# A change to a kernel

A Trainium2 kernel in Tile. Each change is traced through the code before it is run; then its result is given, and at the end why.

## The inputs

From the reference program:

~~~python
D_MODEL = 1024
BATCH = 1
SEQ = 1024
DEPTH = 2
N_MIXERS = 2
HEAD_DIM = 64
MIX_HEADS = 12
MEM_HEADS = 4
MIX_WIDTH = MIX_HEADS * HEAD_DIM
MEM_WIDTH = MEM_HEADS * HEAD_DIM
MEM_TOKENS = 256
MLA_Q_RANK = 384
MLA_KV_RANK = 256
MLA_NOPE_DIM = 64
MLA_ROPE_DIM = 32
MLA_V_DIM = 64
MLA_QK_DIM = MLA_NOPE_DIM + MLA_ROPE_DIM
ROPE_BASE = 10000.0
Q_BLOCK = 128
RWKV_DECAY_RANK = 64
RWKV_A_RANK = 64
RWKV_GATE_RANK = 160
RWKV_GN_EPS = 64e-5
D_FF = 4 * D_MODEL
LN_EPS = 1e-5
RMS_EPS = 1e-6
ALPHA = (2.0 * DEPTH) ** 0.25
BETA = (8.0 * DEPTH) ** -0.25
N_MLA_LAYERS = (DEPTH + 1) // 2
N_RWKV_LAYERS = DEPTH // 2
MLA_IN_COLS = MLA_Q_RANK + MLA_KV_RANK + MLA_ROPE_DIM + MEM_WIDTH
RWKV_TM_COLS = 3 * MIX_WIDTH + RWKV_DECAY_RANK + RWKV_A_RANK + RWKV_GATE_RANK
RWKV_IN_COLS = RWKV_TM_COLS + MEM_WIDTH
kernel_name = "mla_rwkv7_interleaved_deepnorm_memory"
~~~

The reference program's inputs, by name, type and shape:

~~~text
x: float32 [1, 1024, 1024]
mem: float32 [1, 256, 1024]
positions: int32 [1, 1024]
mem_ln_g: float32 [1024]
mem_ln_b: float32 [1024]
w_mem_kv: float32 [1024, 512]
mla_w_in: float32 [1, 1024, 928]
mla_q_norm: float32 [1, 384]
mla_w_q_up: float32 [1, 384, 1152]
mla_kv_norm: float32 [1, 256]
mla_w_kv_up: float32 [1, 256, 1536]
rwkv_w_in: float32 [1, 1024, 2848]
rwkv_mu: float32 [1, 2592]
rwkv_w0: float32 [1, 768]
rwkv_w2: float32 [1, 64, 768]
rwkv_a0: float32 [1, 768]
rwkv_a2: float32 [1, 64, 768]
rwkv_g2: float32 [1, 160, 768]
rwkv_k_k: float32 [1, 768]
rwkv_k_a: float32 [1, 768]
rwkv_r_k: float32 [1, 12, 64]
rwkv_gn_g: float32 [1, 768]
rwkv_gn_b: float32 [1, 768]
w_out: float32 [2, 1024, 1024]
ln1_g: float32 [2, 1024]
ln1_b: float32 [2, 1024]
w_ff1: float32 [2, 1024, 4096]
w_ff2: float32 [2, 4096, 1024]
ln2_g: float32 [2, 1024]
ln2_b: float32 [2, 1024]
~~~

## The kernel

This version passes the check below. Parts that the changes do not touch are left out, as marked.

~~~python
import math
from contextlib import ExitStack
import numpy as np
import concourse.bass as bass
import concourse.tile as tile
from concourse import mybir
from concourse._compat import with_exitstack
F32 = mybir.dt.float32
F32R = mybir.dt.float32r
BF16 = mybir.dt.bfloat16
I32 = mybir.dt.int32
AF = mybir.ActivationFunctionType
ALU = mybir.AluOpType
AX = mybir.AxisListType
PSUM = bass.MemoryType.PSUM
DRAM = bass.MemoryType.DRAM
P = 128
T = 1024
D = 1024
KT = D // P
H = 512
NPAIR = 6
# ... lines 23 to 29 stand in the diff
QK_SCALE = 96.0 ** -0.5
MEM_SCALE = 64.0 ** -0.5
TWO_PI = 2.0 * math.pi
_COLS = {}
_n = 0
for _name, _w in [("qn", 3), ("kvn", 2), ("mu", 21), ("w0", 6), ("a0", 6), ("kk", 6), ("ka", 6),
                  ("rk", 6), ("gng", 12), ("gnb", 12), ("invf", 1), ("memg", 8), ("memb", 8),
                  ("lng", 24), ("lnb", 24)]:
    _COLS[_name] = _n
    _n += _w
NCOL = _n
def f32(ap):
    return ap.bitcast(F32)
class Halves:
    def __init__(self, *t):
        self.t = t
    def __getitem__(self, i):
# ... lines 47 to 51 left out
class Trunk:
    def __init__(self, ctx, tc, a, out):
        self.ctx, self.tc, self.nc, self.a, self.out = ctx, tc, tc.nc, a, out
        nc = self.nc
        pool = lambda name, bufs=1, **k: ctx.enter_context(tc.tile_pool(name=name, bufs=bufs, reuse_waits="tile", **k))
# ... lines 57 to 65 left out
        self.dp = ctx.enter_context(tc.tile_pool(name="scratch", bufs=1, space=DRAM))
# ... lines 67 to 71 left out
        self.ident = self.cst[:, 0:P]
        self.ones = self.cst[:, P : 2 * P]
        self.new_x()
    def pad(self, pool, n):
        pool.tile([P, n // 4], F32, name="pad", bufs=1)
    def x_tile(self, part, j, dt=F32R):
        return self.xp.tile([P, 4, T], dt, name=f"X{part}{j}", tag=f"X{part}{j}")
# ... lines 79 to 83 left out
    def load_split(self, src, shape, pool=None):
        nc = self.nc
        raw = self.raw()
        n = int(np.prod(shape))
        rv = raw[:, :n]
        if len(shape) == 2:
            rv = rv.rearrange("p (a b) -> p a b", a=shape[0])
        nc.sync.dma_start(rv, src)
        hi, lo = self.split_pair(pool)
        self.split(hi[:, :n], lo[:, :n], raw[:, :n])
        if len(shape) == 2:
            r = lambda t: t[:, :n].rearrange("p (a b) -> p a b", a=shape[0])
            return r(hi), r(lo)
        return hi[:, :n], lo[:, :n]
# ... lines 98 to 102 left out
    def more_weights(self, stack, name):
        wx = stack.enter_context(self.tc.tile_pool(name=name, bufs=2, reuse_waits="tile"))
        wy = stack.enter_context(self.tc.tile_pool(name=name + "r", bufs=1, reuse_waits="tile"))
# ... lines 106 to 112 left out
    def split(self, hi, lo, src):
        h = self.nc.scalar.copy(hi, src)
# ... lines 115 to 141 left out
    def last_layernorm(self, r, g, b, dst, st):
        nc = self.nc
        y, t = self.row_scale(r, st)
        for i, (c, q) in enumerate(((slice(0, H), nc.sync), (slice(H, D), nc.scalar))):
# ... lines 146 to 148 left out
    def row_scale(self, r, st=None):
        nc, sm = self.nc, self.sm
        small = lambda name: sm.tile([P, 2], F32, name=f"ln2_{name}", bufs=2)[:, 0:1]
        mv = sm.tile([P, 2, 2], F32, name="ln2_mv", bufs=2)[:, 0, :]
        halves = range(2 if st is None else 1)
        st = sm.tile([P, 2, 2, 6], F32, name="ln2_st", bufs=2)[:, 0] if st is None else st
# ... lines 155 to 167 left out
    def normalise2(self, r):
        nc, sm = self.nc, self.sm
        small = lambda name: sm.tile([P, 2], F32, name=f"ln2_{name}", bufs=2)
        st = sm.tile([P, 2, 2, 6], F32, name="ln2_st", bufs=2)
        mv = sm.tile([P, 2, 2], F32, name="ln2_mv", bufs=2)
# ... lines 173 to 189 left out
    def columns(self, r, q, psp, x, n, pin=lambda i: i, between=None):
        nc = self.nc
        for jj in range(2):
            ps = psp.tile([P, 2, 2 * P], F32, name="ps_tr", tag="tr")
            for j in range(2):
                k = 4 * q + 2 * jj + j
                for i in range(2):
                    pin(nc.tensor.transpose(ps[:, j, i * P : (i + 1) * P], r[:, i, k * P : (k + 1) * P], self.ident))
# ... lines 198 to 202 left out
    def to_T(self, r, tt, psp, n, pin=lambda i: i, between=None):
        cs = slice(tt * P, (tt + 2) * P)
# ... lines 205 to 208 left out
    def load_rows(self, pool, i, tag):
        t = pool.tile([P, D], F32, name=tag, tag=tag)
        self.nc.sync.dma_start(t, self.a["rows"][i : i + 1, :].broadcast_to([P, D]))
        return t
    def memory(self, mp, psum, mk, mv):
# ... lines 214 to 222 left out
        for t in range(2):
            self.normalise(mt[:, t, :])
            for q in range(2):
                ps = psum(("pt", "o")[q])
                for j in range(4):
                    nc.tensor.transpose(ps[:, j * P : (j + 1) * P], mt[:, t, (4 * q + j) * P : (4 * q + j + 1) * P], self.ident)
# ... lines 229 to 231 left out
                ks, ts_ = slice(4 * q, 4 * q + 4), slice(t * P, (t + 1) * P)
# ... lines 233 to 236 left out
        for u in range(4):
            wh, wl = self.load_split(a["w_mem_kv"].rearrange("(k p) f -> p k f", p=P)[:, 2 * u : 2 * u + 2, :], (2, 512))
            for kk in range(2):
                k = 2 * u + kk
                for m in range(2):
                    ms = slice(m * P, (m + 1) * P)
                    self.mm3(pk[m][:, :NM], wh[:, kk, ms], wl[:, kk, ms], mh[:, k, :], ml[:, k, :], k == 0, k == KT - 1)
                    self.mm3(pv[m][:, :NM], mh[:, k, ms], ml[:, k, ms], wh[:, kk, NM:], wl[:, kk, NM:], k == 0, k == KT - 1)
        for m in range(2):
            nc.scalar.copy(mk[0:64, 2 * m, :], pk[m][0:64, :NM])
            nc.scalar.copy(mk[64:P, 2 * m + 1, :], pk[m][64:P, :NM])
# ... lines 248 to 289 left out
    def fetch_o(self, kt, to=None, cs=slice(0, T)):
        to = kt if to is None else to
        raw = self.raw()[:, cs]
        self.nc.sync.dma_start(raw, self.o_d[kt * P : (kt + 1) * P, cs])
        self.split(self.Xh[:, to, cs], self.Xl[:, to, cs], raw)
    def rope_table(self, tb, pool):
        nc, a = self.nc, self.a
        R, C, S = slice(64, P), slice(64, 96), slice(96, P)
# ... lines 298 to 308 left out
        c2 = round((TWO_PI - c1) * 2.0 ** 21) / 2.0 ** 21
        c3 = TWO_PI - c1 - c2
# ... lines 311 to 319 left out
    def mla(self):
        nc, a, sm = self.nc, self.a, self.sm
        self.o_d = self.dp.tile([D, T], F32, name="o_d0")
        with ExitStack() as so:
            pool = lambda st, name, bufs=1, **k: st.enter_context(self.tc.tile_pool(name=f"at_{name}", bufs=bufs, reuse_waits="tile", **k))
# ... lines 325 to 333 left out
            with ExitStack() as s:
                self.more_weights(s, "wx_at")
                ip = pool(s, "in")
                tp = pool(s, "t", 2)
# ... lines 338 to 348 left out
                cmp_ = ip.tile([P, P], F32, name="cmp")
# ... lines 350 to 353 left out
                def sumsq(ps, h, off):
                    sq = tp.tile([P, H], F32, name="sq", tag="sq")
# ... lines 356 to 455 left out
            with ExitStack() as s:
                kp = pool(s, "k")
# ... lines 458 to 573 left out
    def rwkv(self, rows_src):
        nc, a, sm = self.nc, self.a, self.sm
        res_src = rows_src
        NC = QT // CH
# ... lines 578 to 582 left out
        with ExitStack() as so:
            pool = lambda st, name, bufs=1, **k: st.enter_context(self.tc.tile_pool(name=f"rw_{name}", bufs=bufs, reuse_waits="tile", **k))
# ... lines 585 to 598 left out
            def in_proj(w, h):
                hs = slice(h * H, (h + 1) * H)
                psms.append(psms.pop(0))
# ... lines 602 to 605 left out
            def shifted(ps, m, h, out, pr=None):
                pm = shp.tile([P, H], F32, name="pm", bufs=1)
                if pr is None:
                    pr = shp.tile([P, H + 1], F32, name="pr", bufs=2)
                    nc.scalar.copy(pr[:, 1:], ps)
                if h == 0:
                    nc.gpsimd.memset(pr[:, 0:1], 0.0)
                    carry[m] = sm.tile([P, 1], F32, name="carry", tag="carry", bufs=8)
# ... lines 614 to 618 left out
            def weights(m, pool=None):
                return self.load_split(w_in[:, :, m * P : (m + 1) * P], (8, P), pool)
            def project():
# ... lines 622 to 629 left out
                for m in range(2):
                    w = weights(3 + m)
                    for h in range(2):
                        t = rp.tile([P, H], F32, name="rkv_st")
                        nc.scalar.copy(t, in_proj(w, h))
# ... lines 635 to 638 left out
            def first_out():
                R = self.R = Halves(self.x_tile("h", 1, F32), self.x_tile("l", 1, F32))
                self.Xh, self.Xl = Halves(self.x_tile("h", 0)), Halves(self.x_tile("l", 0))
                for ks in ((0, 1), (2, 3)):
                    for k in ks:
                        self.fetch_o(k)
                    wo = [self.load_split(a["w_out"][1, k * P : (k + 1) * P, :], (1024,)) for k in ks]
                    for tt in range(KT):
                        if ks[0] == 0:
                            nc.sync.dma_start(R[:, tt, :], res_src[tt * P : (tt + 1) * P, :])
                        for nh in range(2):
                            self.out_part(psm, R, tt, nh, ks, wo, ks[0] == 0)
                            yield 1
                self.fetch_o(6, 0)
                self.fetch_o(7, 1)
            def remember():
# ... lines 655 to 663 left out
                def soft(n):
# ... lines 665 to 671 left out
                    nc.scalar.copy(pe, ps)
                    mx = sm.tile([P, 2], F32, name="mmx")
                    l = sm.tile([P, 2], F32, name="ml")
                    nc.vector.tensor_reduce(mx, pe, axis=AX.X, op=ALU.max)
# ... lines 676 to 679 left out
                    nc.vector.tensor_mul(pe, pe, l[:, :, None].broadcast_to([P, 2, NM]))
                def weigh(n):
# ... lines 682 to 684 left out
                    for j in range(4):
                        nc.tensor.transpose(pT[:, j, :], pe[:, j // 2, (j % 2) * P : (j % 2 + 1) * P], self.ident)
                    nc.scalar.copy(pt.rearrange("p a b -> p (a b)"), pT.rearrange("p a b -> p (a b)"))
# ... lines 688 to 692 left out
                    nc.scalar.copy(st[:, i * P : (i + 1) * P], po)
# ... lines 694 to 703 left out
            def fill(n):
                for _ in range(n):
                    if next(pieces, 0) == 0:
                        break
            with ExitStack() as s:
                ip = pool(s, "lora")
                tp = pool(s, "lt", 3)
                psms.append(pool(s, "psm2", 2, space=PSUM))
                psms.append(psms[-1])
# ... lines 713 to 716 left out
                full = lambda name, bufs=1: tp.tile([P, H], F32, name=name, bufs=bufs)
# ... lines 718 to 723 left out
                for i in range(2):
                    nc.sync.dma_start(gb[i], a["rows"][2 + i : 3 + i, :].broadcast_to([P, D]))
                def affine(t):
                    x = af.tile([P, D], F32, name="affx", tag="affx", bufs=2)
# ... lines 728 to 732 left out
                def low_rank():
                    with ExitStack() as st:
                        for ins in self.anchors:
                            st.enter_context(self.tc.issue_after(ins))
                        for i in (0, 1, 3):
                            w = Ws[i]
                            for g in range(0, P, 64 if i < 3 else 32):
                                e = g + (64 if i < 3 else 32)
                                if (g // (e - g)) % 2 == 0:
                                    nc.scalar.copy(w[g:e, :], wl[g:e, i, :])
                                else:
                                    nc.scalar.copy(wt[g:e, :], wl[g:e, i, :])
                                    nc.vector.tensor_sub(w[g:e, :], wl[g:e, i, :], f32(wt[g:e, :]))
                        self.split(Ws[2], Ws[4], wl[:, 2, :])
                for h, m in ((h, m) for h in range(2) for m in range(3)):
                    if h and m == 0:
                        low_rank()
                    hs = slice(h * H, (h + 1) * H)
# ... lines 751 to 758 left out
                    if m == 0:
                        for c, R, fn in (("w", slice(0, 64), AF.Tanh), ("a", slice(64, P), AF.Copy)):
# ... lines 761 to 768 left out
                    else:
# ... lines 770 to 772 left out
                        xt = tp.tile([P, H], F32R, name="xt", bufs=1)
                        nc.scalar.copy(Xg[0:64, hs], x2[0:64, :])
                        nc.scalar.copy(xt[64:P, :], x2[64:P, :])
                        nc.vector.tensor_sub(Xg[64:P, hs], x2[64:P, :], f32(xt[64:P, :]))
                for p in range(NPAIR):
                    pc = slice(p * P, (p + 1) * P)
                    for h in range(2):
                        hs = slice(h * H, (h + 1) * H)
                        for j, bias in enumerate(("w0", "a0", None)):
                            ps = psl.tile([P, H], F32, name="ps_l", tag="l")
                            st = tp.tile([P, H], F32, name="l_st", tag="l_st")
# ... lines 784 to 797 left out
                fill(12)
                psms[:] = [psm]
            with ExitStack() as s:
                kp = pool(s, "k")
                lp = pool(s, "ld", 2)
                tp = pool(s, "t")
                up = pool(s, "u", 2)
                psg = pool(s, "psg", 2, space=PSUM)
                psi = pool(s, "psi", 2, space=PSUM)
                psq = pool(s, "psq", 1, space=PSUM)
                psx = pool(s, "psx", 1, space=PSUM)
                A, B = slice(0, 64), slice(64, P)
                HD = ((A, 0), (B, 1))
                cm = kp.tile([P, 8, P], F32, name="cm")
                nc.sync.dma_start(cm.rearrange("p a b -> p (a b)"), a["consts"][:, 1664:2688])
                MM, blk = (cm[:, i, :] for i in (0, 2))
                M1, M2 = cm[:, 1, 0:CH], cm[:, 1, CH:P]
                selk = cm[:, 4:8, :]
                hsel = kp.tile([P, 2], F32, name="hsel")
                nc.sync.dma_start(hsel, a["consts"][:, 2688:2690])
                rm = kp.tile([P, QT], F32, name="rm")
                nc.vector.memset(rm, 1.0)
                nc.vector.memset(rm.rearrange("p (c t) -> p c t", t=CH)[:, :, 0:1], 0.0)
                cmp_ = kp.tile([P, P], F32, name="cmpk")
# ... lines 822 to 836 stand in the diff
                def prepare(n):
                    d = DU[n] = {}
                    gr, q = n // 4, n % 4
# ... lines 840 to 853 stand in the diff
                        nc.sync.dma_start(t, rkv_d[pa + u].rearrange("(j i) t -> i j t", i=P)[:, :, gs])
                        ld.append(t)
                        t = lp.tile([P, 2, QT], F32, name="sga")
                        nc.sync.dma_start(t, lo_d[pa + u].rearrange("(j i) t -> i j t", i=P)[:, 0:2, gs])
                        sa.append(t)
                    pk = psx.tile([P, 8], F32, name="ps_ss", tag="x")
                    for u in range(2):
                        sq = t1("sq")
                        nc.scalar.activation(sq, ld[u][:, 1, :], AF.Square, scale=self.col("kk", pa + u))
                        for t in range(2):
                            c = 4 * u + 2 * t
                            nc.tensor.matmul(pk[:, c : c + 2], sq[:, t * P : (t + 1) * P], hsel, start=True, stop=True)
                    ss = sm.tile([P, 8], F32, name="ss")
                    nc.vector.tensor_scalar(ss, pk, 1e-24, None, op0=ALU.max)
                    rs = self.rsqrt(ss, 8, "kk")
                    nc.vector.tensor_copy(cmp_[:, 0:8], rs)
                    pT = psx.tile([P, P], F32, name="ps_kT", tag="x")
                    nc.tensor.transpose(pT, cmp_, self.ident)
                    cT = tp.tile([P, P], F32, name="kT")
                    nc.scalar.copy(cT, pT)
                    pb = psx.tile([P, 2, QT], F32, name="ps_kb", tag="x")
                    for u in range(2):
                        for t in range(2):
                            nc.tensor.matmul(pb[:, u, t * P : (t + 1) * P], selk[:, 2 * u + t, :], cT, start=True, stop=True)
                    d["kk"] = []
                    for u in range(2):
                        kk = t1("kk", 2)
# ... lines 881 to 891 stand in the diff
                            nc.tensor.transpose(pv[:, u, t, :], ld[u][:, 2, t * P : (t + 1) * P], self.ident)
                    ev = W.rearrange("p u (w two) h i -> p u w two h i", two=2)
# ... lines 894 to 904 stand in the diff
                    nc.gpsimd.memset(pt[:, :, 0:1], 1.0)
                    nc.scalar.activation(pt[:, :, 1:], c3(L), AF.Exp, scale=-DECAY_C)
                    pi = t1("pi")
                    nc.scalar.activation(pi, L, AF.Exp, scale=DECAY_C)
# ... lines 909 to 951 stand in the diff
                    for t in range(1, 15):
                        w = 15 - t
                        tmp = up.tile([64, 56], F32, name="xtmp", bufs=1)[:, : t * w].rearrange("p (s w) -> p s w", s=t)
                        nc.gpsimd.tensor_mul(tmp, nb[:, t : t + 1, t + 1 :].broadcast_to([64, t, w]), xb[:, 0:t, t : t + 1].broadcast_to([64, t, w]))
                        nc.gpsimd.tensor_add(xb[:, 0:t, t + 1 :], xb[:, 0:t, t + 1 :], tmp)
# ... lines 957 to 962 stand in the diff
                    f2 = lambda t: t.rearrange("p c t -> p (c t)")
                    for M in (M1, M2):
                        for u in range(2):
                            XT = up.tile([P, NC, CH], F32, name="XT", bufs=1)
                            nc.vector.transpose(f2(XT), f2(X[:, u]))
                            pq = psi.tile([P, NC, CH], F32, name="ps_q", tag="i")
                            for c in range(NC):
                                for R, hd in HD:
                                    nc.tensor.matmul(pq[R, c, :], N[R, u, c, :], XT[R, c, :], start=True, stop=True)
                            Q = up.tile([P, NC, CH], F32, name="Q")
                            nc.vector.tensor_mul(Q, pq, M[:, None, :].broadcast_to([P, NC, CH]))
                            px = psi.tile([P, NC, CH], F32, name="ps_x", tag="i")
                            for c in range(NC):
                                for R, hd in HD:
                                    nc.tensor.matmul(px[R, c, :], Q[R, c, :], X[R, u, c, :], start=True, stop=True)
# ... lines 978 to 984 stand in the diff
                    U2 = range(2)
                    yq = psq.tile([P, 2, NC, CH], F32, name="ps_y", tag="y")
                    first = []
                    def tail(c):
                        for u in U2:
                            for R, hd in HD:
                                mm(yq[R, u, c, :], Rm[R, u, c, :], W[R, u, c, hd, :], start=False, stop=True, skip_group_check=True)
                    anchors.clear()
                    for c in range(NC):
                        more = c < NC - 1 or nW is not None
                        qt = psq.tile([P, 2, 3, CH], F32, name="ps_q", tag="q")
                        with ExitStack() as order:
                            for i, (u, R, hd) in enumerate((u, R, hd) for u in U2 for R, hd in HD):
                                m = mm(qt[R, u, 0, :], ark[:, u, c, hd, 0:64], W[:, u, c, hd, :], start=i < 2, stop=True, skip_group_check=True)
                                if i == 0:
                                    anchors.append(m.ins)
                                if i < 2:
                                    order.enter_context(self.tc.issue_after(m.ins))
                            if more:
                                for u in U2:
                                    for R, hd in HD:
                                        mm(qt[R, u, 2, :], self.ident[:, 64 * hd : 64 * hd + 64], W[:, u, c, hd, :], start=False, stop=False, skip_group_check=True)
                        Rs = up.tile([P, 2, CH], F32, name="Rs", bufs=1)
                        nc.vector.tensor_copy(Rs, qt[:, :, 0, :])
                        with ExitStack() as order:
                            for ins in first:
                                order.enter_context(self.tc.issue_after(ins))
                            for u in U2:
                                for R, hd in HD:
                                    i = mm(yq[R, u, c, :], ark[:, u, c, hd, 64:P], W[:, u, c, hd, :], start=len(first) < 2, stop=False, skip_group_check=True)
                                    if len(first) < 2:
                                        first.append(i.ins)
                                        order.enter_context(self.tc.issue_after(i.ins))
                        for u in U2:
                            for R, hd in HD:
                                mm(qt[R, u, 1, :], X[R, u, c, :], Rs[R, u, :], start=False, stop=True, skip_group_check=True)
                        if c:
                            tail(c - 1)
                        for R, hd in HD:
                            nc.vector.tensor_copy(W[R, :, c, hd, :], qt[R, :, 1, :])
                        if more:
                            for u in U2:
                                for R, hd in HD:
                                    mm(qt[R, u, 2, :], bkt[:, u, c, 64 * hd : 64 * hd + 64], W[:, u, c, hd, :], start=False, stop=True, skip_group_check=True)
                            for R, hd in HD:
                                dst = W[R, :, c + 1, hd, :] if c < NC - 1 else nW[R, :, 0, hd, :]
                                nc.vector.tensor_mul(dst, qt[R, :, 2, :], pC[R, :, c : c + 1].broadcast_to([64, 2, CH]))
                    tail(NC - 1)
                    nc.scalar.copy(yd.rearrange("p u c i -> p (u c i)"), yq.rearrange("p u c i -> p (u c i)"))
                def finish(n):
                    d = DU.pop(n)
                    pa, gs = d["pa"], d["gs"]
                    y8 = d["yd"].rearrange("p u c i -> p (u c) i")
                    gt = tp.tile([P, 2, QT], F32, name="gt")
# ... lines 1039 to 1041 left out
                    nc.vector.tensor_reduce(mn, y8, axis=AX.X, op=ALU.add)
                    nc.vector.tensor_scalar(mn, mn, 1.0 / CH, None, op0=ALU.mult)
                    nc.vector.tensor_sub(y8, y8, mn[:, :, None].broadcast_to([P, 8, CH]))
                    ysq = tp.tile([P, 8, CH], F32, name="ysq", tag="o")
                    nc.scalar.activation(ysq, y8, AF.Square)
                    nc.vector.tensor_reduce(vr, ysq, axis=AX.X, op=ALU.add)
                    nc.vector.tensor_scalar(vr, vr, 1.0 / CH, 64e-5, op0=ALU.mult, op1=ALU.add)
                    rs2 = self.rsqrt(vr, 8, "gn")
                    nc.vector.tensor_mul(y8, y8, rs2[:, :, None].broadcast_to([P, 8, CH]))
                    o = tp.tile([P, 2, QT], F32, name="o", tag="o")
                    po = psx.tile([P, 2, NC, CH], F32, name="ps_yo", tag="x")
                    for u in range(2):
                        for c in range(NC):
                            for R, hd in HD:
                                nc.tensor.matmul(po[R, u, c, :], d["yd"][R, u, c, :], self.ident[R, R], start=True, stop=True)
                    for u in range(2):
                        j = pa + u
                        nc.scalar.activation(c3(o[:, u, :]), po[:, u], AF.Identity, scale=self.col("gng", j), bias=self.col("gnb", j))
                    nc.vector.tensor_add(o, o, d["bv"])
                    nc.vector.tensor_mul(o, o, gt)
# ... lines 1062 to 1089 stand in the diff
        ps = psm.tile([P, H], F32, name="ps_o", tag="mm")
        for k, (wh, wl) in zip(ks, wo):
            self.mm3(ps, self.Xh[:, k, ts_], self.Xl[:, k, ts_], wh[:, ns], wl[:, ns], k == ks[0], k == ks[-1])
        if first:
            nc.vector.scalar_tensor_tensor(R[:, tt, ns], R[:, tt, ns], ALPHA, ps, op0=ALU.mult, op1=ALU.add)
        else:
            nc.vector.tensor_add(R[:, tt, ns], R[:, tt, ns], ps)
    def out_row(self, pso, R, tt, ks, wo, first):
        nc = self.nc
        ts_ = slice(tt * P, (tt + 1) * P)
        ps = pso.tile([P, D], F32, name="ps_o", tag="o2")
        for nh in range(2):
            ns = slice(nh * H, (nh + 1) * H)
            for k, (wh, wl) in zip(ks, wo):
                self.mm3(ps[:, ns], self.Xh[:, k, ts_], self.Xl[:, k, ts_], wh[:, ns], wl[:, ns], k == ks[0], k == ks[-1])
        if first:
            nc.vector.scalar_tensor_tensor(R[:, tt, :], R[:, tt, :], ALPHA, ps, op0=ALU.mult, op1=ALU.add)
        else:
            nc.vector.tensor_add(R[:, tt, :], R[:, tt, :], ps)
    def out_and_ff(self, layer, res_src, res_dst, last, R=None):
# ... lines 1110 to 1114 left out
        pool_of = lambda st: lambda name, bufs=1, **k: st.enter_context(self.tc.tile_pool(name=f"{name}{layer}", bufs=bufs, reuse_waits="tile", **k))
        wv = a["w_ff1"][layer].rearrange("(k p) f -> p k f", p=P)
        quad = lambda t: t.rearrange("p (a b) -> p a b", b=P)
        T0, T1 = slice(0, H), slice(H, T)
        with ExitStack() as s:
# ... lines 1120 to 1127 left out
            with ExitStack() as s1:
                pool = pool_of(s1)
                np_ = pool("nw")
                tp = pool("tb")
                new = lambda i, dt=F32R: np_.tile([P, 4, T], dt, name=f"N{i}", tag=f"N{i}")
                TB = [tp.tile([P, 4, 1024], F32R, name=f"TB{i}") for i in range(2)]
                blk = lambda t: t.rearrange("p a (b c) -> p (a b) c", c=H)
                T2, T3 = ([blk(TB[i][:, 2 * j : 2 * j + 2, :]) for i in range(2)] for j in range(2))
# ... lines 1136 to 1140 left out
                def products(ps, A, B, fresh):
                    for k in range(4):
                        for i, (x, y) in enumerate(((0, 0), (0, 1), (1, 0))):
                            yield nc.tensor.matmul(ps, A[x][:, k, :], B[y][:, k, :], start=fresh and k == 0 and i == 0,
                                                   stop=k == 3 and i == 2, skip_group_check=True)
                def ahead(p):
                    if not SR:
                        SR.append(region(0))
                    cq.append(slot(F32))
# ... lines 1150 to 1153 left out
                    we.append({"A11": [quad(t[:, 0:H]) for t in z], "A12": [quad(t[:, H:]) for t in z]})
                rawp = pool("traw1")
                eb = []
                def blocks(p, pool=None):
                    raw, w = [], {}
                    for j in range(2):
# ... lines 1160 to 1162 left out
                        raw.append(t)
# ... lines 1164 to 1168 left out
                    if p >= EARLY:
                        wb = [t.rearrange("p (k f) -> p k f", k=4) for t in self.split_pair()]
                        w["A12"], w["A22"] = ([t[:, :, c] for t in wb] for c in (slice(0, P), slice(P, 2 * P)))
                        self.split(wb[0], wb[1], raw[1])
                    else:
                        if p % 2 == 0:
                            eb.append(self.split_pair())
# ... lines 1176 to 1189 left out
                with ExitStack() as s2:
# ... lines 1191 to 1197 left out
                    span = lambda tt: (slice(tt * P, (tt + 2) * P), slice(tt % 4 * P, (tt % 4 + 2) * P), tt // 2 % 2)
                    rows_of = lambda tt: R.t[tt // 4][:, tt % 4 : tt % 4 + 2, :]
                    def norm(tt):
                        chain.append(self.normalise2(rows_of(tt)))
                        nc.sync.dma_start(n_d[tt * P : (tt + 2) * P, :].rearrange("(t p) d -> p t d", p=P), rows_of(tt))
                    def first_half(tt):
                        cs, es, i = span(tt)
                        norm(tt)
                        for q, K in enumerate((K0, K1)):
                            self.columns(rows_of(tt), q, pst, B0[q][i], 2 * layer)
                            split(K, cs, B0[q][i])
                    def second_half(tt, between):
                        cs, es, i = span(tt)
                        x0, x1, t = (xq.tile([P, 4, 2 * P], F32, name=n, tag=n, bufs=b) for n, b in (("x0", 2), ("x1", 1), ("xt", 1)))
                        for q, x in enumerate((x0, x1)):
                            self.columns(rows_of(tt), q, pst, x, 2 * layer, pin, between)
# ... lines 1214 to 1227 left out
                    if R is None:
# ... lines 1229 to 1233 left out
                        wo = []
                        for k in range(8):
                            to = (TB[k // 2][:, 2 * (k % 2), :], TB[k // 2][:, 2 * (k % 2) + 1, :]) if k < 4 else slot_pair() if k < 6 else self.split_pair()
                            wo.append(self.load_into(a["w_out"][layer, k * P : (k + 1) * P, :], *to))
                        for h in (0, 4):
                            for tt in range(h, h + 4):
                                self.out_row(pso, R, tt, range(4), wo, True)
                            for tt in range(h, h + 4):
                                self.out_row(pso, R, tt, range(4, 8), wo[4:], False)
# ... lines 1243 to 1247 left out
                    else:
                        K1 = new(0), new(1)
                        region = lambda i: self.x_tile("hl"[i], 1)
                        part, wo = [(6, 0), (7, 1), (4, 2), (5, 3)], self.wo
                        for k, _ in part[2:]:
                            wo.append(self.load_into(a["w_out"][layer, k * P : (k + 1) * P, :], *slot_pair()))
                        self.fetch_o(4, 2, slice(QT * 3, T))
                        self.fetch_o(5, 3, slice(QT * 3, T))
                        for tt in range(KT):
                            self.out_row(pso, R, tt, range(4), wo, False)
# ... lines 1258 to 1267 left out
                    def early():
                        for p in range(EARLY):
                            if p >= 2:
                                ahead(p)
                            c = cq[p][:, 0:H]
                            A, B = bank(psB, "ps_f"), bank(psA, "ps_f2")
                            yield from products(A, we[p]["A11"], B11, True)
                            nc.scalar.copy(c, A)
                            yield from products(B, we[p]["A12"], B21, True)
                            nc.vector.tensor_add(c, c, B)
                            As.append(A)
                            todo.append(p)
                    stream = early()
                    def fill(*counts):
                        def between(g):
                            for _, m in zip(range(counts[g]), stream):
                                pin(m)
                        return between
                    second_half(4, fill(0, 6, 6, 16))
                    rest = second_half(6, fill(0, 6, 6, 99))
                    SR.append(region(1))
# ... lines 1289 to 1295 left out
                T4 = [blk(t4p.tile([P, 2, 1024], F32R, name=f"T4{i}")) for i in range(2)]
                self.pad(t4p, 224)
                for i in range(2):
                    split(T4, slice(2 * i * P, 2 * (i + 1) * P), B0[1][i])
                cring = [cp[:, i, :] for i in range(2)] + [B0[1][i].rearrange("p a b -> p (a b)")[:, j * H : (j + 1) * H] for i in range(2) for j in range(2)]
                def product(ps, A, B, fresh):
                    for _ in products(ps, A, B, fresh):
                        pass
                def buffer():
                    cring.append(cring.pop(0))
# ... lines 1306 to 1313 left out
                def first(p, w):
                    A, B = bank(psB, "ps_f"), bank(psB, "ps_f2")
                    product(A, w["A11"], B11, True)
                    cq.append(slot(F32))
# ... lines 1318 to 1357 left out
                for p in range(NFF // 2):
                    w = blocks(p) if p else w0
                    A = As[p] if p < EARLY else first(p, w)
# ... lines 1361 to 1369 left out
    def second_product(self, layer, res_dst, last, n_d, h_rows, s, pool_of, pst, slot, cp):
# ... lines 1371 to 1373 left out
        N = NFF // 2
# ... lines 1375 to 1378 left out
        two = lambda t, n=2: t[:, : n * H].rearrange("p (n t) -> p n t", n=n)
        full = [[two(t[:, i + j, :]) for j in range(2)] for t in parts for i in (0, 2)]
        R = pool("res").tile([P, KT, D], F32, name="R")
# ... lines 1382 to 1384 left out
        D_ = lambda p, n: (ka if p < N // 2 else kb)[:, p % (N // 2) : p % (N // 2) + n, :]
        psx = pool("psx", 2, space=PSUM)
        X = [p.tile([P, H], F32, name="ps_y", tag=t) for p, t in ((psx, "x"), (psx, "x"), (pst, "tr"), (pst, "tr"))]
# ... lines 1388 to 1437 left out
        def fill(stream, n=6):
            def between(g):
                for _, m in zip(range(n), stream):
                    pin(m)
            return between
# ... lines 1443 to 1480 left out
        for p in steps:
# ... lines 1482 to 1485 left out
            A, B = operand(hidden(S2_, p), next(home)), operand(t22, next(home))
# ... lines 1487 to 1534 left out
        for i, p in enumerate(steps):
# ... lines 1536 to 1541 left out
            A, B = operand(hidden(A22_, p), z[0]), operand(D_(p, 2), z[1])
# ... lines 1543 to 1581 left out
def pack(inputs):
# ... lines 1583 to 1594 left out
    rkv = lambda m: [m[..., j * 768 + p * P : j * 768 + (p + 1) * P] for p in range(NPAIR) for j in range(3)]
# ... lines 1596 to 1629 left out
        for hd in range(2):
# ... lines 1631 to 1635 left out
    t1, t2 = w[:, 640:656], w[:, 656:672]
# ... lines 1637 to 1658 left out
def kernel(**inputs):
# ... lines 1660 to 1664 left out
    for name, v in packed.items():
        v = np.ascontiguousarray(v)
        arrays[f"in_{name}_dram"] = v
        args.append(nc.dram_tensor(f"in_{name}_dram", v.shape, mybir.dt.from_np(v.dtype), kind="ExternalInput").ap())
    args.append(nc.dram_tensor("out_0_dram", (T, D), F32, kind="ExternalOutput").ap())
# ... lines 1670 to 1673 left out
~~~

## The check

Each version is built for the chip and then run in the instruction-level simulator with its race detector on. The run must end, and the outputs must be finite and agree with the reference within bounds. A version can fail by a data race, a semaphore race, a deadlock, NaN or inf, wrong values, a read of memory that it has not written, or a refusal by the build. The simulator fills memory that was never written with NaN and refuses most reads of bytes that still belong to an earlier tile. Tile gives a tile its slot at its first write; tiles of one tag take their slots in the order in which the code first writes them, while other ready work may be reordered; a deadlock over slots is found when the kernel is built. The race detector takes semaphore waits and drains, with what follows from them, as order. Queue order serves between TensorE's matmuls and transposes, except in the row-tile case below; on another engine it does not order a compute instruction's write after an earlier compute instruction's read, whatever the distance. It also counts as data races, when nothing orders them, two engines on one PSUM bank and 32-partition quadrant, reads included; two matmuls from different row tiles of one tiling mode into one bank and quadrant; and two Pool instructions in which different Q7 cores both read or both write the same 16 partitions, the cores being counted from each operand's start partition. A wait on an engine's compute instruction covers its earlier compute instructions. Most reads of SBUF or PSUM bytes last written under another tensor's name are refused, padding included.

## Change 1, to the kernel above

~~~diff
--- before.py
+++ after.py
@@ -23,7 +23,7 @@
 NFF = 4096 // P
 NM = 256
 CH = 64
-FILL = (4, 4, 3, 4, 5, 3, 11, 9, 8, 9, 9, 0, 7)
+FILL = (4, 3, 4, 3, 4, 3, 11, 9, 7, 7, 7, 7, 7)
 QT = 256
 ALPHA = 4.0 ** 0.25
 DECAY_C = math.exp(-0.5)
@@ -822,15 +822,14 @@
                 self.pad(kp, 96)
                 self.pad(tp, 96)
                 ARK = [kp.tile([P, 2, NC, 2, P], F32, name=f"ARK{i}") for i in range(2)]
-                BKz = kp.tile([P, NC, 2, P], F32, name="BKz")
-                for t in [cmp_, BKz]:
-                    nc.gpsimd.memset(t, 0.0)
+                nc.gpsimd.memset(cmp_, 0.0)
+                nc.gpsimd.memset(ARK[0], 0.0)
                 PITCH = 16 * QT * 2 + 16
                 ND, XD = ([self.dp.tile([8, PITCH], F32, name=f"{c}{i}") for i in range(2)] for c in ("nd", "xd"))
                 rows_of = lambda t, hd: t.rearrange("a b -> (a b)")[4 * PITCH * hd : 4 * PITCH * hd + 64 * 512].rearrange("(s f) -> s f", f=512)
                 blocks_of = lambda t, h: t[h, 0 : 16 * 512].rearrange("(s u t) -> u s t", s=16, u=8)[:, :, 0:16]
                 for t in XD:
-                    nc.sync.dma_start(t.rearrange("a b -> (a b)").rearrange("(p f) -> p f", p=P), BKz.rearrange("p c h t -> p (c h t)")[:, 0 : PITCH // 16])
+                    nc.sync.dma_start(t.rearrange("a b -> (a b)").rearrange("(p f) -> p f", p=P), ARK[0].rearrange("p u c h t -> p (u c h t)")[:, 0 : PITCH // 16])
                 c3 = lambda t: t.rearrange("p (c t) -> p c t", t=CH)
                 t1 = lambda name, bufs=1, tag=None: tp.tile([P, QT], F32, name=name, tag=tag or name, bufs=bufs)
                 DU = {}
@@ -840,14 +839,9 @@
                     d["gs"] = gs = slice(q * QT, (q + 1) * QT)
                     d["pa"] = pa = 2 * gr
                     d["ark"] = ARK[n % 2]
-                    d["N"], d["R"] = (up.tile([P, 2, NC, CH], F32, name=c) for c in "NR")
+                    d["NR"] = up.tile([P, 2, NC, 2 * CH], F32, name="NR", bufs=3)
                     d["pC"] = up.tile([P, 2, NC], F32, name="pC", bufs=3)
-                    d["bv"] = up.tile([P, 2, QT], F32, name="bv")
-                    d["bkt"] = up.tile([P, 2, NC, P], F32, name="bkt")
-                    d["W"] = W = up.tile([P, 2, NC, 2, CH], F32, name="W")
-                    if q == 0:
-                        nc.gpsimd.memset(W[A, :, 0, 0, :], 0.0)
-                        nc.gpsimd.memset(W[B, :, 0, 1, :], 0.0)
+                    d["AR"], d["BK"], d["rkk"] = [], [], []
                     ld, sa = [], []
                     for u in range(2):
                         t = lp.tile([P, 3, QT], F32, name="rkv")
@@ -881,11 +875,39 @@
                         nc.vector.scalar_tensor_tensor(kk, ld[u][:, 1, :], self.col("kk", pa + u), pb[:, u, :], op0=ALU.mult, op1=ALU.mult)
                         d["kk"].append(kk)
                     d["ld"], d["sa"] = ld, sa
-                def products(n):
+                def early(n):
                     d = DU[n]
-                    ld, W = d["ld"], d["W"]
                     for u in range(2):
-                        unit(d, u, ld[u], d["sa"][u], d["kk"][u])
+                        decays(d, u, d["ld"][u], d["sa"][u], d["kk"][u])
+                    substitute(n)
+                def late(n):
+                    d = DU[n]
+                    ld = d["ld"]
+                    d["bv"] = up.tile([P, 2, QT], F32, name="bv")
+                    d["bkt"] = up.tile([P, 2, NC, P], F32, name="bkt")
+                    d["W"] = W = up.tile([P, 2, NC, 2, CH], F32, name="W")
+                    if n % 4 == 0:
+                        nc.gpsimd.memset(W[A, :, 0, 0, :], 0.0)
+                        nc.gpsimd.memset(W[B, :, 0, 1, :], 0.0)
+                    for u in range(2):
+                        ark, AR, BK = d["ark"][:, u], d["AR"][u], d["BK"][u]
+                        ga = psg.tile([P, NC, P], F32, name="ps_ga", tag="g")
+                        for c in range(NC):
+                            for R, hd in HD:
+                                nc.tensor.matmul(ga[HD[1 - hd][0], c, :], BK[R, c, 1, :], AR[R, c, :, :].rearrange("p h t -> p (h t)"), start=True, stop=True)
+                        for R, hd in HD:
+                            O = HD[1 - hd][0]
+                            nc.scalar.copy(ark[R, :, hd, :], AR[R].rearrange("p c h t -> p c (h t)"))
+                            nc.vector.tensor_mul(ark[O, :, hd, :], ga[O], MM[O, None, :].broadcast_to([64, NC, P]))
+                        pbk = psg.tile([P, NC, P], F32, name="ps_bk", tag="g")
+                        for c in range(NC):
+                            for j in range(2):
+                                for R, hd in HD:
+                                    nc.tensor.matmul(pbk[HD[(j + hd) % 2][0], c, R], BK[R, c, j, :], self.ident[R, R], start=True, stop=True)
+                        nc.scalar.copy(d["bkt"][:, u], pbk)
+                        pbv = psx.tile([P, QT], F32, name="ps_bv", tag="x")
+                        nc.tensor.matmul(pbv, blk, d["rkk"][u], start=True, stop=True)
+                        nc.vector.tensor_mul(d["bv"][:, u, :], pbv, ld[u][:, 2, :])
                     pv = psg.tile([P, 2, 2, P], F32, name="ps_vt", tag="g")
                     for u in range(2):
                         for t in range(2):
@@ -894,11 +916,10 @@
                     for e, R in ((0, A), (1, B)):
                         nc.scalar.copy(ev[B, :, :, e, 0, :], pv[R, :, :, 0:64])
                         nc.scalar.copy(ev[A, :, :, e, 1, :], pv[R, :, :, 64:P])
-                def unit(d, u, rkv, sga, kk):
+                def decays(d, u, rkv, sga, kk):
                     p = d["pa"] + u
-                    r, k, v = (rkv[:, j, :] for j in range(3))
+                    r, k = rkv[:, 0, :], rkv[:, 1, :]
                     sg, at = sga[:, 0, :], sga[:, 1, :]
-                    ark, Rm, Nm, bkz = d["ark"][:, u], d["R"][:, u], d["N"][:, u], BKz
                     L = t1("L")
                     nc.vector.tensor_tensor_scan(L, rm, sg, 0.0, op0=ALU.mult, op1=ALU.add)
                     pt = tp.tile([P, NC, CH + 1], F32, name="pt")
@@ -909,43 +930,31 @@
                     nc.scalar.copy(d["pC"][:, u, :], pt[:, :, CH])
                     tk = t1("tk")
                     nc.scalar.activation(tk, at, AF.Identity, scale=self.col("ka", p), bias=oka[:, p : p + 1])
-                    AR = tp.tile([P, NC, 2, CH], F32, name="AR")
+                    AR = tp.tile([P, NC, 2, CH], F32, name="AR", bufs=2)
                     F = tp.tile([P, NC, 2, CH], F32, name="F")
+                    BK = tp.tile([P, NC, 2, CH], F32, name="BK", bufs=2)
                     nc.vector.scalar_tensor_tensor(AR[:, :, 0, :], c3(kk), -1.0, pt[:, :, 0:CH], op0=ALU.mult, op1=ALU.mult)
                     nc.vector.tensor_mul(F[:, :, 0, :], c3(kk), c3(at))
                     nc.vector.tensor_mul(F[:, :, 1, :], c3(k), c3(tk))
                     nc.vector.tensor_mul(AR[:, :, 1, :], c3(r), pt[:, :, 1:])
-                    bz = lambda hd: bkz[:, :, hd, :].rearrange("p c (h t) -> p c h t", h=2)
-                    nc.vector.tensor_mul(bz(0)[A], F[A], c3(pi)[A][:, :, None, :].broadcast_to([64, NC, 2, CH]))
-                    for j in range(2):
-                        nc.vector.tensor_mul(bz(1)[B, :, j, :], F[B, :, 1 - j, :], c3(pi)[B])
-                    for R, hd in HD:
-                        ga = psg.tile([P, NC, P], F32, name="ps_ga", tag="g")
-                        for c in range(NC):
-                            nc.tensor.matmul(ga[:, c, :], bkz[:, c, hd, :], AR[:, c, :, :].rearrange("p h t -> p (h t)"), start=True, stop=True)
-                        nc.vector.tensor_mul(ark[:, :, hd, :], ga, MM[:, None, :].broadcast_to([P, NC, P]))
-                        nc.scalar.copy(Nm[R], ark[R, :, hd, 0:64])
-                        nc.scalar.copy(Rm[R], ark[R, :, hd, 64:P])
-                        nc.scalar.copy(ark[R, :, hd, :], AR[R].rearrange("p c h t -> p c (h t)"))
-                    for c2 in range(0, NC, 2):
-                        pbk = psg.tile([P, 2, 4, CH], F32, name="ps_bk", tag="g")
-                        for c in range(2):
-                            for hd in range(2):
-                                nc.tensor.transpose(pbk[:, c, 2 * hd : 2 * hd + 2, :], bkz[:, c2 + c, hd, :], self.ident)
-                        nc.scalar.copy(d["bkt"][:, u, c2 : c2 + 2, :].rearrange("p c (h j) -> p c h j", h=2), pbk[:, :, 0:4:3, :])
-                    rkk = t1("rkk", tag="sq")
+                    nc.vector.tensor_mul(BK, F, c3(pi)[:, :, None, :].broadcast_to([P, NC, 2, CH]))
+                    ga = psg.tile([P, NC, P], F32, name="ps_gn", tag="g")
+                    for c in range(NC):
+                        for R, hd in HD:
+                            nc.tensor.matmul(ga[R, c, :], BK[R, c, 0, :], AR[R, c, :, :].rearrange("p h t -> p (h t)"), start=True, stop=True)
+                    nc.vector.tensor_mul(d["NR"][:, u], ga, MM[:, None, :].broadcast_to([P, NC, P]))
+                    rkk = t1("rkk", 2)
                     nc.vector.scalar_tensor_tensor(c3(rkk), c3(r), self.col("rk", p), F[:, :, 1, :], op0=ALU.mult, op1=ALU.mult)
-                    pbv = psx.tile([P, QT], F32, name="ps_bv", tag="x")
-                    nc.tensor.matmul(pbv, blk, rkk, start=True, stop=True)
-                    nc.vector.tensor_mul(d["bv"][:, u, :], pbv, v)
-                def invert(n):
-                    d = DU[n]
-                    N = d["N"]
+                    d["AR"].append(AR)
+                    d["BK"].append(BK)
+                    d["rkk"].append(rkk)
+                def substitute(n):
                     nd, xd = ND[n % 2], XD[n % 2]
+                    N = DU[n]["NR"].rearrange("p u c t -> p (u c) t")[:, :, 0:CH]
                     nb = up.tile([64, 16, 16], F32, name="nb", bufs=1)
                     xb = up.tile([64, 16, 16], F32, name="xb", bufs=1)
                     for R, hd in HD:
-                        nc.sync.dma_start(rows_of(nd, hd), N[R].rearrange("p u c t -> p (u c t)"))
+                        nc.sync.dma_start(rows_of(nd, hd).rearrange("s (a t) -> s a t", t=CH), N[R])
                     for h in range(8):
                         nc.sync.dma_start(nb[8 * h : 8 * h + 8], blocks_of(nd, h))
                     nc.gpsimd.tensor_copy(xb, nb)
@@ -957,6 +966,10 @@
                     nc.gpsimd.memset(xb.rearrange("p s t -> p (s t)")[:, 0:256:17], 1.0)
                     for h in range(8):
                         nc.sync.dma_start(blocks_of(xd, h), xb[8 * h : 8 * h + 8])
+                def merge(n):
+                    d = DU[n]
+                    xd = XD[n % 2]
+                    N = d["NR"][:, :, :, 0:CH]
                     d["X"] = X = up.tile([P, 2, NC, CH], F32, name="X")
                     for R, hd in HD:
                         nc.sync.dma_start(X[R].rearrange("p u c t -> p (u c t)"), rows_of(xd, hd))
@@ -978,7 +991,8 @@
                             nc.vector.tensor_add(X[:, u], X[:, u], px)
                 def sequence(n):
                     d = DU[n]
-                    ark, Rm, bkt, W, X, pC = (d[k] for k in ("ark", "R", "bkt", "W", "X", "pC"))
+                    ark, bkt, W, X, pC = (d[k] for k in ("ark", "bkt", "W", "X", "pC"))
+                    Rm = d["NR"][:, :, :, CH:]
                     d["yd"] = yd = up.tile([P, 2, NC, CH], F32, name="yd", bufs=1)
                     nW = DU[n + 1]["W"] if n % 4 < 3 else None
                     mm = nc.tensor.matmul
@@ -1062,28 +1076,30 @@
                     nc.sync.dma_start(self.o_d[pa * P : (pa + 2) * P, gs].rearrange("(u i) t -> i u t", i=P), o)
                 N = 2 * NPAIR
                 prepare(0)
-                products(0)
-                invert(0)
+                early(0)
+                late(0)
+                merge(0)
                 fill(FILL[12])
                 prepare(1)
-                products(1)
+                early(1)
+                late(1)
                 for n in range(N):
                     sequence(n)
                     if n + 1 < N:
-                        invert(n + 1)
+                        merge(n + 1)
                     if n + 2 < N:
                         prepare(n + 2)
+                        early(n + 2)
                     finish(n)
                     if n + 2 < N:
-                        products(n + 2)
+                        late(n + 2)
                     for c, m in enumerate(anchors):
                         with self.tc.issue_after(m):
                             fill((FILL[n] + c) // NC)
-                    if n == N - 2:
-                        fill(99)
-                        self.wo = [self.load_split(a["w_out"][1, k * P : (k + 1) * P, :], (1024,)) for k in (6, 7)]
-                        for kt in (4, 5):
-                            self.fetch_o(kt, kt - 2, slice(0, QT * 3))
+                fill(99)
+                self.wo = [self.load_split(a["w_out"][1, k * P : (k + 1) * P, :], (1024,)) for k in (6, 7)]
+                for kt in (4, 5):
+                    self.fetch_o(kt, kt - 2, slice(0, QT * 3))
     def out_part(self, psm, R, tt, nh, ks, wo, first):
         nc = self.nc
         ts_, ns = slice(tt * P, (tt + 1) * P), slice(nh * H, (nh + 1) * H)
~~~

### Trace

1. The diff, hunk by hunk.
- `FILL`: new counts for filler pieces.
- `BKz` removed; `ARK[0]` is zeroed and is the source of the zero fill of `XD`.
- `prepare`: `N` and `R` become one tile `NR` (bufs=3); `bv`, `bkt`, `W` and the `W` memsets leave.
- `products` splits into `early` and `late`; `late` has new matmuls into `ga`, `pbk` (pool psg, tag "g") and `pbv` (psx, tag "x").
- `unit` becomes `decays`: `AR`, `BK`, `rkk` at bufs=2; new matmuls into `ps_gn` (tag "g").
- `invert` splits into `substitute` and `merge`; `N` is a strided view of `NR`.
- `sequence`: `Rm` is `NR[..., CH:]`.
- Main loop reordered; `fill(99)`, `self.wo` and `fetch_o` move after the loop.

2. Zero fill. PITCH = 16·256·2+16 = 8208; 8·8208/128 = 513 = PITCH//16. `ARK[0]` is 2·4·2·128 = 2048 floats per partition, all written by `nc.gpsimd.memset(ARK[0], 0.0)`, so columns 0:513 are in bounds and written under that name. The later writes of `late(0)` into `ARK[0]` follow a DMA read of the same tile, which Tile tracks. `ARK[1]` is fully written before reading: for hd=0 the copy covers A and the multiply covers B, for hd=1 the reverse.

3. `ps_gn` in `decays`. Shape [128, 4, 128] fp32 = 2048 B, one bank. For c=0: hd=0 reads rows 0:64 and writes `ga[0:64, 0, :]`; hd=1 reads rows 64:128 and writes `ga[64:128, 0, :]`. Two row tiles, one bank. Do they share a quadrant? Row tile A always writes quadrants 0 and 1, row tile B quadrants 2 and 3, for c=0 to 3. No quadrant has two row tiles, so the check's rule is not met. Each matmul has start=True and stop=True, so cleared bits harm nothing.

4. `ps_ga` in `late`: `nc.tensor.matmul(ga[HD[1 - hd][0], c, :], BK[R, c, 1, :], AR[R, c, :, :]...)`. hd=0: rows A, output partitions 64:128. hd=1: rows B, output partitions 0:64. Quadrants 2 and 3 are written by row tile A only, quadrants 0 and 1 by row tile B only. Within this tile the row tiles stay apart. The following `tensor_mul(ark[O, :, hd, :], ga[O], MM[O, ...])` has one PSUM input and one SBUF input, all starting at O: legal.

5. `ps_bk` in `late`: `pbk = psg.tile([P, NC, P], F32, ...)`, again 2048 B, one bank. The matmul is `nc.tensor.matmul(pbk[HD[(j + hd) % 2][0], c, R], BK[R, c, j, :], self.ident[R, R], start=True, stop=True)`. K=64 and M=64 in every one, so all are of one tiling mode. First trip, n=0, u=0, c=0:
- j=0, hd=0: rows 0:64, output partitions 0:64, columns 0:64.
- j=0, hd=1: rows 64:128, output partitions 64:128, columns 64:128.
- j=1, hd=0: rows 0:64, output partitions 64:128, columns 0:64.
- j=1, hd=1: rows 64:128, output partitions 0:64, columns 64:128.
The second and third are adjacent in the TensorE queue, come from different row tiles, and both write quadrants 2 and 3 of this bank. The first and fourth do the same on quadrants 0 and 1. At c=1 the first matmul (rows A, partitions 0:64) directly follows the fourth of c=0 (rows B, partitions 0:64). c=3 repeats the pattern at columns 384:512 of the bank.

6. Does anything order them? All 16 matmuls read `BK` and `self.ident`, both ready before the first, and write disjoint columns of one tile. No instruction of another engine touches `pbk` until `nc.scalar.copy(d["bkt"][:, u], pbk)` after the loop. Tile gives two TensorE instructions on one bank queue order only, and no line adds a wait or drain. The Trainium skill, page "PSUM — Partial Sum Buffer", states that different row tiles may not access one bank at the same time, that software must synchronise them, and that such writes into one bank and quadrant raised the collision error at four or more fp32 columns; here each writes 64. Disjoint columns do not help, since the rule goes by bank and quadrant. The removed code used `nc.tensor.transpose` over all 128 rows of `bkz`, a single row tile. This is a data race in `late(0)`, u=0, on every schedule.

7. Values of `bkt`, for completeness. Old layout: hd=0 columns held [b; k] down the partitions, hd=1 columns [k; b]. New: column block A gets j=0 at A and j=1 at B; column block B gets j=0 at B and j=1 at A. This matches `W`, whose state sits at R and whose v sits opposite. `ark[O, :, hd, :]` holds the k rows times `MM[O]`, while `NR` uses `MM[R]` on the b rows, the same partitions of `MM` as the old product. The contents of `MM` are packed in lines left out.

8. Could the build deadlock first, over slots?
- `AR`, `BK`, `rkk` (bufs=2): `early(n)` takes two of each; `late(n)` releases them and precedes `early(n+1)` in the code. `early(n+2)` at trip n needs `late(n+1)`, written at trip n−1. No cycle.
- `NR` (bufs=3): at trip n, NR(n) is read by `sequence(n)`, NR(n+1) by `merge(n+1)`, NR(n+2) is written in `early(n+2)`; three live. NR(3) waits for `sequence(0)`, already earlier.
- `W` (bufs=2): `nW = DU[n + 1]["W"]` exists, as `late(n+1)` was traced at trip n−1 (`late(1)` before the loop). W(n+2) is first written after `sequence(n)`.
- `bv` (bufs=2): `late(n+2)` follows `finish(n)`, the reader of bv(n).
- `rkv` (bufs=2): two per n, last read in `late(n)`; `prepare(n+1)` follows it.
- tag "x" (bufs=1) and tag "g" (bufs=2): each tile's readers depend only on earlier code.
No slot waits on later code.

9. Space. Per partition, removed: `BKz` 4096 B, `N` and `R` 2·2·2048 = 8192 B. Added: `NR` 3·4096 = 12288 B, second `AR` 2048 B, `BK` 4096 B, `rkk` 2048 B. Net +8192 B. The other pools' sizes are in lines left out, so the total cannot be formed; a refusal for space remains possible. PSUM tags and sizes stay at one bank each.

10. `substitute`: `rows_of(nd, hd)` is [64, 512], viewed as [64, 8, 64]; `N[R]` is [64, 8, 64] with step 128 and runs of 256 B. Shapes agree. `ND[n % 2]` and `XD[n % 2]`: `substitute(n+2)` follows `merge(n)`, the reader of that `xd`; these are pool tiles, so Tile orders the reuse.

11. Tail. `fetch_o(kt, kt - 2, slice(0, QT * 3))` for kt=4, 5 reads `o_d` columns 0:768, written by `finish(8)` to `finish(10)`, all earlier. `FILL[0..3]` fell from 15 to 14 and `first_out` fetches rows 0 to 3 of `o_d`; the generator's order against `finish` lies in lines left out.

12. Weighing. The row-tile conflict on `ps_bk` is certain from the printed indices and is met in `late(0)`, before any piece filled in the loop. A refusal for space would come earlier but is only possible. The filler order is later and unshown. The forecast is a data race on the PSUM bank of `pbk`.

Verdict before the run: it fails with a data race (chance of passing: 5 in 100).

### Result

The version failed with a data race.

~~~text
PsumBankConflict: PSUM bank conflict (core 0): PE WRITE(ps_bk_11071) and the earlier PE WRITE(ps_bk_11071) both use PSUM bank 2, partitions 64-95, and nothing orders them: the earlier instruction is PE instruction #6389 and engine PE is only synchronized with PE instructions through #6376. PSUM collision: two Tensor Engine matmuls from different row tiles (stationary operands at SBUF partitions 64 and 0, tiling mode 64x64) write the same PSUM bank quadrant (partitions 64-127 and 64-127) without ordering. The PE array runs different row tiles of one tiling mode concurrently; on trn2 this is NRT error 1004 (PSUM_COLLISION) at 4 or more fp32 columns per matmul and silently wrong sums at 1-2 columns.
Prior Instruction I-11073 :  PE Matmult out=[dt.float32@ps_bk_11071_set+32832:[[512, 64], [1, 64]]] in=[dt.float32@cst_75_set+16704:[[260, 64], [1, 64]], dt.float32@BK_10941_set+32768:[[512, 64], [1, 64]]] start_tensor_calc=True stop_tensor_calc=True tile_size=(64, 64) tile_position=(64, 64) 
Current Instruction I-11074 :  PE Matmult out=[dt.float32@ps_bk_11071_set+32768:[[512, 64], [1, 64]]] in=[dt.float32@cst_75_set:[[260, 64], [1, 64]], dt.float32@BK_10941_set+64:[[512, 64], [1, 64]]] start_tensor_calc=True stop_tensor_calc=True tile_size=(64, 64) tile_position=(0, 64) 
~~~

## Trying a fix

Steps 5 and 6 found this: I-11073 is j=0, hd=1, I-11074 is j=1, hd=0, both at c=0 on partitions 64-127 of `ps_bk` in bank 2. Each row tile needs its own bank, and `hd` picks the row tile, so one tile per `hd` suffices; its columns are already its own.

~~~diff
--- before.py
+++ after.py
@@ -900,10 +900,10 @@
                             nc.scalar.copy(ark[R, :, hd, :], AR[R].rearrange("p c h t -> p c (h t)"))
                             nc.vector.tensor_mul(ark[O, :, hd, :], ga[O], MM[O, None, :].broadcast_to([64, NC, P]))
-                        pbk = psg.tile([P, NC, P], F32, name="ps_bk", tag="g")
-                        for c in range(NC):
-                            for j in range(2):
-                                for R, hd in HD:
-                                    nc.tensor.matmul(pbk[HD[(j + hd) % 2][0], c, R], BK[R, c, j, :], self.ident[R, R], start=True, stop=True)
-                        nc.scalar.copy(d["bkt"][:, u], pbk)
+                        for R, hd in HD:
+                            pbk = psg.tile([P, NC, CH], F32, name="ps_bk", tag="g")
+                            for c in range(NC):
+                                for j in range(2):
+                                    nc.tensor.matmul(pbk[HD[(j + hd) % 2][0], c, :], BK[R, c, j, :], self.ident[R, R], start=True, stop=True)
+                            nc.scalar.copy(d["bkt"][:, u, :, R], pbk)
                         pbv = psx.tile([P, QT], F32, name="ps_bv", tag="x")
                         nc.tensor.matmul(pbv, blk, d["rkk"][u], start=True, stop=True)
~~~

Each `ps_bk` tile now takes writes from one row tile, and two live tiles never share a bank. Reuse of a "g" slot waits for the ScalarE or VectorE reader, which orders the older matmuls. The two copies fill both column halves of `bkt`. No SBUF or PSUM slot is added. `ps_gn` and `ps_ga` keep row tiles on separate quadrants. A later race or a value fault, hidden so far, is the remaining risk. Chance of passing: 83 in 100.

The patched version passed the check.

The pass confirms that giving each `hd` its own `ps_bk` tile cures the fault and keeps the change; the version was not run on a chip. "Each row tile needs its own bank" is too wide: in `ps_gn` two row tiles share a bank on separate quadrants. Given up is slack in tag "g": with two slots, the `hd` = 1 tile may have to wait for the readers of `ps_ga` or of the `hd` = 0 tile. No other printed place needs mending.

## Why change 1 failed

The rule that decides comes from the check, and the Trainium skill, page "PSUM — Partial Sum Buffer", agrees: row tiles of one mode must not write one bank and quadrant unordered, whatever the columns. Before the change one full-height row tile wrote the whole of `pbk`, so queue order was enough. A chip would be harmed too: that page reports error 1004 at four or more fp32 columns, and these matmuls write 64 (not run on a chip).

The trace in hindsight. Steps 5 and 6 decided it. Step 6 is inexact where it says that all 16 matmuls write disjoint columns: `j` = 0 and `j` = 1 of one `hd` write the same 64 columns on opposite partition halves. It is the operand rows, one row tile per `hd`, that let one tile per `hd` suffice; the column split by `hd` lets each tile be half as wide. Steps 7, 9 and 11 rested on left-out lines (contents of `MM`, pool sizes, filler order). The first run reached the simulator, so the build had accepted the space of step 9 and the slots of step 8. The patched version passes with only the `pbk` lines changed, which settles `ps_ga`, the `MM` halves and the filler order for the simulator alone.

To carry over. When full 128-row TensorE instructions are replaced by 64-row matmuls into one PSUM tile, list for each matmul its operand rows and its output partitions. Any quadrant of a bank written from two row tiles of one tiling mode with only queue order between them is a collision, even at disjoint columns.
